# A change to a kernel

A Trainium2 kernel in Tile. Each change is traced through the code before it is run; then its result is given, and at the end why.

## The inputs

From the reference program:

~~~python
D_MODEL = 1024
BATCH = 1
SEQ = 1024
DEPTH = 2
DEC_BATCH = 8
DEC_SEQ = 1
PAST_LEN = 1024
PAGE_SIZE = 128
N_META = 16
HEAD_DIM = 64
ATT_WIDTH = D_MODEL // 2
ATT_HEADS = ATT_WIDTH // HEAD_DIM
ATT_KV_HEADS = ATT_HEADS // 4
KV_WIDTH = ATT_KV_HEADS * HEAD_DIM
WINDOW = 128
ATT_BLOCK = 128
ROPE_THETA = 10000.0
S5_WIDTH = D_MODEL // 4
S5_GROUP_CH = 16
S5_GROUPS = S5_WIDTH // S5_GROUP_CH
S5_STATE = 64
SSD_WIDTH = D_MODEL // 4
SSD_HEAD_DIM = 64
SSD_HEADS = SSD_WIDTH // SSD_HEAD_DIM
SSD_GROUPS = 2
SSD_STATE = 64
SSD_CONV = 4
SSD_CHUNK = 128
SSD_CONV_DIM = SSD_WIDTH + 2 * SSD_GROUPS * SSD_STATE
MIX_WIDTH = ATT_WIDTH + S5_WIDTH + SSD_WIDTH
N_IN = ATT_WIDTH + 2 * KV_WIDTH + S5_WIDTH + SSD_WIDTH + SSD_CONV_DIM + SSD_HEADS
FFN_HIDDEN = ((8 * D_MODEL + 3 * 256 - 1) // (3 * 256)) * 256
NORM_EPS = 1e-6
kernel_name = "hymba_swa_s5_ssd_decoder_step"
F32 = jnp.float32
_first_inputs = setup_inputs
_narrow_inputs = setup_inputs
~~~

The reference program's inputs, by name, type and shape:

~~~text
x_prompt: float32 [1, 1024, 1024]
x_sample: float32 [8, 1, 1024]
cache_k: float32 [2, 8, 128, 2, 64]
cache_v: float32 [2, 8, 128, 2, 64]
state_s5_re: float32 [2, 8, 16, 64]
state_s5_im: float32 [2, 8, 16, 64]
state_ssd_conv: float32 [2, 8, 3, 512]
state_ssd: float32 [2, 8, 4, 64, 64]
meta_tokens: float32 [16, 1024]
ln1_g: float32 [2, 1024]
w_in: float32 [2, 1024, 1796]
attn_sinks: float32 [2, 8]
attn_out_g: float32 [2, 512]
s5_a_re: float32 [2, 16, 64]
s5_a_im: float32 [2, 16, 64]
s5_log_dt: float32 [2, 16]
s5_b_re: float32 [2, 16, 64, 16]
s5_b_im: float32 [2, 16, 64, 16]
s5_c_re: float32 [2, 16, 16, 64]
s5_c_im: float32 [2, 16, 16, 64]
s5_d: float32 [2, 256]
s5_glu_w: float32 [2, 256, 256]
s5_glu_b: float32 [2, 256]
s5_out_g: float32 [2, 256]
ssd_conv_w: float32 [2, 4, 512]
ssd_conv_b: float32 [2, 512]
ssd_dt_bias: float32 [2, 4]
ssd_a_log: float32 [2, 4]
ssd_d: float32 [2, 4]
ssd_norm_g: float32 [2, 256]
w_out: float32 [2, 1024, 1024]
ln2_g: float32 [2, 1024]
w_gate: float32 [2, 1024, 2816]
w_up: float32 [2, 1024, 2816]
w_down: float32 [2, 2816, 1024]
lnf_g: float32 [1024]
~~~

## The kernel

This version passes the check below. Parts that the changes do not touch are left out, as marked.

~~~python
import math
from contextlib import ExitStack
import concourse.bass as bass
import concourse.tile as tile
from concourse import mybir
F32 = mybir.dt.float32
F32R = mybir.dt.float32r
BF16 = mybir.dt.bfloat16
AF = mybir.ActivationFunctionType
ALU = mybir.AluOpType
AX = mybir.AxisListType
PSUM = bass.MemoryType.PSUM
DRAM = bass.MemoryType.DRAM
D = 1024
NMETA = 16
SEQ = 1024
NDEC = 8
NTOK = NMETA + SEQ + NDEC
DEPTH = 2
FH = 2816
NHID = FH // 128
TH = (528, 520)
T0 = (0, 528)
NPR = (528, 512)
CH = (((0, 264), (264, 528)), ((0, 264), (264, 520)))
CHN = (((16, 272), (272, 528)), CH[1])
NK8 = (66, 64)
HGROUPS = ((0, 8), (8, 16), (16, 22))
EPS = 1e-6
MT = ["xs0", "xs1", "B", "C", "dt", "u0", "u1", "k", "v", "q0", "q1", "q2", "q3", "z0", "z1"]
def build(ctx, tc, A):
    nc = tc.nc
    V, S, G, PE = nc.vector, nc.scalar, nc.gpsimd, nc.tensor
    cst = ctx.enter_context(tc.tile_pool(name="cst", bufs=1))
    hlp = ctx.enter_context(tc.tile_pool(name="hlp", bufs=8))
    hhp = ctx.enter_context(tc.tile_pool(name="hhp", bufs=8))
    wp = ctx.enter_context(tc.tile_pool(name="wp", bufs=3))
    stp = ctx.enter_context(tc.tile_pool(name="stp", bufs=3))
    ftp = ctx.enter_context(tc.tile_pool(name="ftp", bufs=2))
    slp = ctx.enter_context(tc.tile_pool(name="slp", bufs=28))
    smp = ctx.enter_context(tc.tile_pool(name="smp", bufs=16))
    kvp = ctx.enter_context(tc.tile_pool(name="kvp", bufs=1))
    big = ctx.enter_context(tc.tile_pool(name="big", bufs=2, space=PSUM))
    mxp = ctx.enter_context(tc.tile_pool(name="mxp", bufs=6, space=PSUM))
    drp = ctx.enter_context(tc.tile_pool(name="drp", bufs=1, space=DRAM))
    uid = [0]
    def nm(s):
        uid[0] += 1
        return f"{s}_{uid[0]}"
    lend = {"from": "s", "half": None, "psum": "o"}
    PSB = {"o": 3, "a": 3}
    def slot():
        if lend["from"] == "hl":
            t = lend["half"]
            if t is not None:
                lend["half"] = None
                return t
            t = hlp.tile([128, 2, 528], F32R, tag="hl", name=nm("hs"))
            lend["half"] = t[:, 1].bitcast(F32)
            return t[:, 0].bitcast(F32)
        return slp.tile([128, 528], F32, tag="s", name=nm("s"))
    def rounded2():
        if lend["from"] == "hl":
            t = hlp.tile([128, 2, 528], F32R, tag="hl", name=nm("hr"))
            return t[:, 0], t[:, 1]
        return [slp.tile([128, 528], F32R, tag="s", name=nm("r")) for _ in range(2)]
    def together(*jobs):
        alive = list(jobs)
        while alive:
            for job in list(alive):
                g, lend["from"], lend["psum"] = job
                if next(g, job) is job:
                    alive.remove(job)
        lend.update({"from": "s", "half": None, "psum": "o"})
    def steps(g, n):
        for _ in range(n):
            next(g, None)
    def one_by_one(*jobs):
        for g in jobs:
            together((g, "s", "o"))
    def small():
        return smp.tile([128, 64], F32, tag="m" + lend["psum"], name=nm("m"), bufs=8)
    def pbig():
        return big.tile([128, 512], F32, tag="b", name=nm("pb"))
    def pmx():
        return mxp.tile([128, 512], F32, tag="x" + lend["psum"], name=nm("px"), bufs=PSB[lend["psum"]])
    def dram(shape, s):
        return drp.tile(shape, F32, tag=nm("d" + s), name=nm("d" + s))
    def const(shape, s, dt=F32):
        return cst.tile(shape, dt, tag=nm("c" + s), name=nm("c" + s))
    def load(out, in_):
        nc.sync.dma_start(out=out, in_=in_)
    evn = [0]
    def evac(out, in_):
        evn[0] += 1
        if evn[0] % 2:
            S.copy(out, in_)
        else:
            V.tensor_copy(out, in_)
# ... lines 100 to 115 left out
    def load_consts():
        load(tri, A["tri"])
        load(kvsel, A["kvsel"])
        load(mask, A["mask"])
    def par(name, l=None):
        o, n = po[name]
        if l is None:
            return pk[:, o:o + n]
        n //= DEPTH
        return pk[:, o + l * n:o + (l + 1) * n]
    x = [None, None]
    def load_x(hf):
        x[hf] = [slp.tile([128, 528], F32, tag="s", name=nm("x")) for k in range(8)]
        for c0, c1 in CH[hf]:
            for k in range(8):
                load(x[hf][k][:, c0:c1], A["xt"][k, :, T0[hf] + c0:T0[hf] + c1])
    def weights(src, nk, parts=1):
        raw = wp.tile([128, 8, 128], F32, tag="wr", name=nm("wr"), bufs=2)
        with tc.high_priority(offset=3000):
            load(raw[:, 0:nk], src)
        wh = wp.tile([128, 8, 128], F32R, tag="wh", name=nm("wh"))
        wl = wp.tile([128, 8, 128], F32R, tag="wl", name=nm("wl"))
        cuts = [nk * i // parts for i in range(parts + 1)]
        for a, b in zip(cuts, cuts[1:]):
            S.copy(wh[:, a:b], raw[:, a:b])
        for a, b in zip(cuts, cuts[1:]):
            V.tensor_sub(wl[:, a:b], raw[:, a:b], wh[:, a:b].bitcast(F32))
        return wh, wl
    def weights_dt(l, mi):
        raw = wp.tile([128, 8, 128], F32, tag="wr", name=nm("wr"), bufs=2)
        with tc.high_priority(offset=3000):
            load(raw, A["w_in"][l, mi])
        wh = wp.tile([128, 8, 128], F32R, tag="wh", name=nm("wh"))
        S.copy(wh, raw)
        wl = wp.tile([128, 8, 128], F32R, tag="wl", name=nm("wl"))
        S.copy(wl, raw)
        V.tensor_sub(wl[:, :, 32:36], raw[:, :, 0:4], wh[:, :, 0:4].bitcast(F32))
        return wh, wl
    def split(dst, cols, src, eng=None):
        h, l = dst[:, 0, cols], dst[:, 1, cols]
        S.copy(h, src)
        (eng or V).tensor_sub(l, src, h.bitcast(F32))
    def mm3(ps, w, acts, c0, c1):
        wh, wl = w
        n = len(acts)
        for k in range(n):
            ah, al = acts[k][:, 0, c0:c1], acts[k][:, 1, c0:c1]
            PE.matmul(ps, wh[:, k, :], ah, start=(k == 0), stop=False)
            PE.matmul(ps, wh[:, k, :], al, start=False, stop=False)
            PE.matmul(ps, wl[:, k, :], ah, start=False, stop=(k == n - 1))
    def rstd_of(tiles, c0, c1, nfeat, scale2, out=None):
        n = c1 - c0
        acc = None
        for t in tiles:
            acc = add_square(acc, t[:, c0:c1], n)
        return rstd_sum(acc, n, scale2 / nfeat, out)
    def add_square(acc, t, n, eng=None):
        sq = ftp.tile([128, 264], F32, tag="sq", name=nm("sq"), bufs=4)
        S.activation(sq[:, :n], t, AF.Square)
        if acc is None:
            return sq
        (eng or G).tensor_tensor(acc[:, :n], acc[:, :n], sq[:, :n], ALU.add)
        return acc
    def rstd_sum(acc, n, scale, out=None):
        rs = ftp.tile([128, 264], F32, tag="rs", name=nm("rs")) if out is None else out
        S.copy(rs[:, :n], rstd_rows(acc, n, scale))
        return rs
    def rstd_diag(acc, n, scale):
        nb = -(-n // 128)
        w = n // nb
        ps = pmx()
        for j in range(nb):
            PE.matmul(ps[0:w, 504 + j:505 + j], acc[:, j * w:j * w + w], ones[:, 0:1], start=True, stop=True)
        sm = small()[0:w, 0:nb]
        S.activation(sm, ps[0:w, 504:504 + nb], AF.Sqrt, bias=epst[0:w, 0:1], scale=scale)
        V.reciprocal(sm, sm)
        dg = ftp.tile([128, 264], F32, tag="dg", name=nm("dg"))
        V.tensor_mul(dg[0:w, :n].rearrange("p (j q) -> p j q", j=nb), ident[0:w, 0:w].unsqueeze(1).to_broadcast([w, nb, w]),
                     sm.unsqueeze(2).to_broadcast([w, nb, w]))
        return w, dg
    def rstd_rows(acc, n, scale):
        w, dg = rstd_diag(acc, n, scale)
        ps = pmx()
        PE.matmul(ps[:, :n], ones[0:w, :], dg[0:w, :n], start=True, stop=True)
        return ps[:, :n]
    def norm_split(tiles, chunks, nfeat, gains, outs):
        for c0, c1 in chunks:
            n = c1 - c0
            rs = rstd_of(tiles, c0, c1, nfeat, 1.0)
            for i, t in enumerate(tiles):
                xn = ftp.tile([128, 264], F32, tag="xn", name=nm("xn"), bufs=4)
                V.scalar_tensor_tensor(xn[:, :n], t[:, c0:c1], gains[:, i:i + 1], rs[:, :n], ALU.mult, ALU.mult)
                split(outs[i], slice(c0, c1), xn[:, :n], G if i % 2 else V)
    def norm_inplace(tiles, chunks, nfeat, gains, scale2=1.0):
        for c0, c1 in chunks:
            n = c1 - c0
            rs = rstd_of(tiles, c0, c1, nfeat, scale2)
            for i, t in enumerate(tiles):
                V.scalar_tensor_tensor(t[:, c0:c1], t[:, c0:c1], gains[:, i:i + 1], rs[:, :n], ALU.mult, ALU.mult)
    def hl():
        return hlp.tile([128, 2, 528], F32R, tag="hl", name=nm("hl"))
    def hh():
        return hhp.tile([128, 2, 528], F32R, tag="hh", name=nm("hh"))
    def chunks_of(l, hf):
        return CH[hf] if l + 1 < DEPTH else CHN[hf]
    P = {}
    for l in range(DEPTH):
        for hf in range(2):
            T = TH[hf]
            for n_ in ("xs0", "xs1", "B", "C", "k", "v", "z0", "z1"):
                P[l, hf, n_] = dram([128, T], n_)
            P[l, hf, "dt"] = dram([4, T], "dt")
            P[l, hf, "u"] = dram([2, 128, 8 * NK8[hf]], "u")
            P[l, hf, "ud"] = dram([2, 128, NDEC], "ud")
            P[l, hf, "q"] = dram([4, 128, T], "q")
            P[l, hf, "mixa"] = dram([4, 128, T], "mixa")
            for j in range(4):
                P[l, hf, f"mix{j}"] = P[l, hf, "mixa"][j]
            for j in range(4, 8):
                P[l, hf, f"mix{j}"] = dram([128, T], "mix")
    def in_norm(l, hf, new):
        xn = [new() for _ in range(8)]
        g = par("ln1", l)
        rs = slot()
        for c0, c1 in CH[hf]:
            acc = None
            for k, t in enumerate(x[hf]):
                h, lo = xn[k][:, 0, c0:c1], xn[k][:, 1, c0:c1]
                S.activation(h, t[:, c0:c1], AF.Copy, scale=g[:, k:k + 1])
                V.scalar_tensor_tensor(lo, t[:, c0:c1], g[:, k:k + 1], h.bitcast(F32), ALU.mult, ALU.subtract)
                acc = add_square(acc, t[:, c0:c1], c1 - c0)
            rstd_sum(acc, c1 - c0, 1.0 / D, rs[:, c0:c1])
        return xn, rs
    def in_proj(l, hf, xr, early=False):
        xn, rs = xr
        bn = [0]
        T = TH[hf]
        nk = NK8[hf]
        for mi, name in enumerate(MT):
            w = weights(A["w_in"][l, mi], 8) if name != "dt" else weights_dt(l, mi)
            st = stp.tile([128, 528], F32, tag="st", name=nm("st"))
            for c0, c1 in CH[hf]:
                n = c1 - c0
                bn[0] += 1
                if early and bn[0] % 2:
                    ps = mxp.tile([128, 512], F32, tag="xa", name=nm("px"), bufs=PSB["a"])
                else:
                    ps = pbig()
                if name == "dt":
                    for k in range(8):
                        PE.matmul(ps[:, :n], w[1][:, k, :], xn[k][:, 0, c0:c1], start=(k == 0), stop=False)
                        PE.matmul(ps[:, :n], w[0][:, k, :], xn[k][:, 1, c0:c1], start=False, stop=(k == 7))
                    S.copy(st[0:4, c0:c1], ps[32:36, :n])
                    V.tensor_add(st[0:4, c0:c1], st[0:4, c0:c1], ps[0:4, :n])
                    V.tensor_mul(st[0:4, c0:c1], st[0:4, c0:c1], rs[0:4, c0:c1])
                    continue
                mm3(ps[:, :n], w, xn, c0, c1)
                if name[0] == "u":
                    e = min(c1, NPR[hf])
                    sv = st[:, 0:8 * nk].rearrange("p (s k) -> p k s", s=8)
                    by8 = lambda t: t.rearrange("p (k s) -> p k s", s=8)
                    V.tensor_mul(sv[:, c0 // 8:e // 8, :], by8(ps[:, :e - c0]), by8(rs[:, c0:e]))
                    if e < c1:
                        V.tensor_mul(st[:, e:c1], ps[:, e - c0:n], rs[:, e:c1])
                else:
                    V.tensor_mul(st[:, c0:c1], ps[:, :n], rs[:, c0:c1])
            with tc.high_priority(offset=3000):
                if name == "dt":
                    load(P[l, hf, "dt"], st[0:4, :T])
                elif name[0] == "u":
                    load(P[l, hf, "u"][int(name[1])], st[:, :8 * nk])
                    if T > 8 * nk:
                        load(P[l, hf, "ud"][int(name[1])], st[:, 8 * nk:T])
                elif name[0] == "q":
                    load(P[l, hf, "q"][int(name[1])], st[:, :T])
                else:
                    load(P[l, hf, name], st[:, :T])
            yield
    S5 = {}
    def s5_prep(l):
# ... lines 296 to 298 left out
        def t8():
            cnt[0] += 1
            return sc[:, cnt[0] - 1, :]
        def mul(a, b, o=None):
            o = t8() if o is None else o
            V.tensor_mul(o, a, b)
            return o
        def add(a, b, o=None):
            o = t8() if o is None else o
            V.tensor_add(o, a, b)
            return o
        def sub(a, b, o=None):
            o = t8() if o is None else o
            V.tensor_sub(o, a, b)
            return o
        def ts(a, s1, s2, o0, o1, o=None):
            o = t8() if o is None else o
            V.tensor_scalar(o, a, s1, s2, o0, o1)
            return o
        def stt(a, s, b, o0, o1, o=None):
            o = t8() if o is None else o
            V.scalar_tensor_tensor(o, a, s, b, o0, o1)
            return o
# ... lines 322 to 331 left out
        c1 = 6.28125
# ... lines 333 to 340 left out
        def horner(cs):
            q = t8()
            V.tensor_scalar_mul(q, z, cs[-1])
            for c in cs[-2::-1]:
                V.scalar_tensor_tensor(q, q, c, z, ALU.add, ALU.mult)
            return q
# ... lines 347 to 349 left out
        sh = stt(qs, 1.0, h, ALU.add, ALU.mult)
        ch = t8()
        V.tensor_scalar_add(ch, qc, 1.0)
        sp = stt(sh, 2.0, ch, ALU.mult, ALU.mult)
        cp = mul(sh, sh)
        V.tensor_scalar(cp, cp, -2.0, 1.0, ALU.mult, ALU.add)
        pw = cst.tile([128, 2, 9, 8], F32, tag=f"pw{l}", name=f"pw{l}")
# ... lines 357 to 363 left out
        def cmul(ar, ai, br, bi, orr, oi):
            mul(ar, br, t1)
            mul(ai, bi, t2)
            sub(t1, t2, orr)
            mul(ar, bi, t1)
            mul(ai, br, t2)
            add(t1, t2, oi)
# ... lines 371 to 384 left out
        V.reciprocal(den, den)
        xr = t8()
        V.tensor_scalar_add(xr, pr[1], -1.0)
        fr, fi = t8(), t8()
        mul(xr, are, t1)
        mul(pi[1], aim, t2)
        add(t1, t2, fr)
        mul(fr, den, fr)
        mul(pi[1], are, t1)
        mul(xr, aim, t2)
        sub(t1, t2, fi)
        mul(fi, den, fi)
# ... lines 397 to 404 left out
        def b16(t):
            return t.unsqueeze(2).to_broadcast([128, 8, 16])
# ... lines 407 to 443 left out
        r8 = cst.tile([128, 8], F32, tag=f"r8{l}", name=f"r8{l}")
# ... lines 445 to 474 left out
        for p in range(0, 8, 2):
# ... lines 476 to 479 left out
            def pb(e, t, n):
                return t[:, e, 0:n, p:p + 2].rearrange("p d a -> p a d")
            def pw_(e):
                return pb(e, pw, 9).unsqueeze(3).to_broadcast([128, 2, 9, 16])
            def cw_(t):
                return t[:, p:p + 2, :].unsqueeze(2).to_broadcast([128, 2, 9, 16])
            def pv_(e):
                return pb(e, rpw, 8).unsqueeze(2).to_broadcast([128, 2, 16, 8])
            def cv_(t):
                return t[:, p:p + 2, :].unsqueeze(3).to_broadcast([128, 2, 16, 8])
# ... lines 490 to 514 left out
            load(dV[p:p + 2].rearrange("a p e n -> p a e n"), vs[:, 0:512].rearrange("p (a e n) -> p a e n", a=2, e=2))
            if pk_ is None:
                pk_ = pmx()
            for a in range(2):
# ... lines 519 to 538 left out
    def s5(l, hf):
        tabs, tabr, dV, dW, dT, pw, r8 = S5[l]
        nk = NK8[hf]
        T = TH[hf]
# ... lines 543 to 548 left out
        if dec:
            s0 = kvp.tile([128, 2, 8, 8], F32, tag="s5st", name=nm("s5st"))
# ... lines 551 to 554 left out
            hn = kvp.tile([128, 2, 8, 8], F32, tag="s5hn", name=nm("s5hn"))
        car = kvp.tile([128, 2, 8], F32, tag=f"s5car{hf}", name=nm("s5car"))
        ys = []
        for r in range(2):
# ... lines 559 to 563 left out
            ut = kvp.tile([128, 8, 80], F32, tag="ut", name=nm("ut"))
# ... lines 565 to 576 left out
            def vmat(p, e, h):
                o = ((p % 2) * 2 + e) * 128 + 64 * h
                return vm[p // 2][:, o:o + 64]
            pre, pim = pmx(), pmx()
            for p in range(4):
                for e, ps in ((0, pre), (1, pim)):
                    for h in range(2):
                        PE.matmul(ps[64 * h:64 * h + 64, p * nu:(p + 1) * nu], vmat(p, e, h), uf[:, 2 * p + h, :],
                                  start=True, stop=True)
            pri = [ps[:, :4 * nu].rearrange("p (a k) -> p a k", a=4) for ps in (pre, pim)]
            prv, piv = [v[:, :, 0:nk] for v in pri]
            C_, S_ = tcv[:, 0, :, 0:nk], tcv[:, 1, :, 0:nk]
# ... lines 589 to 599 left out
            if dec:
                ab = [pw[:, e, 1, 4 * r:4 * r + 4].unsqueeze(2).to_broadcast([128, 4, 8]) for e in range(2)]
                st0 = [s0[:, e, 4 * r:4 * r + 4, :] for e in range(2)]
                q1, q2 = small(), small()
                q1, q2 = q1[:, 0:32].rearrange("p (a b) -> p a b", a=4), q2[:, 0:32].rearrange("p (a b) -> p a b", a=4)
                for e in range(2):
                    G.tensor_tensor(q1, ab[0], st0[e], ALU.mult)
                    G.tensor_tensor(q2, ab[1], st0[1 - e], ALU.mult)
                    G.tensor_tensor(q1, q1, q2, ALU.subtract if e == 0 else ALU.add)
# ... lines 609 to 655 left out
            if dec:
                yt2 = smp.tile([16, 8, 8], F32, tag="yd", name=nm("yd"), bufs=1)
# ... lines 658 to 681 left out
        Y = []
# ... lines 683 to 694 left out
        Z = [slot(), slot()]
# ... lines 696 to 715 left out
    def ssd(l, hf):
        T, NP = TH[hf], NPR[hf]
# ... lines 718 to 722 left out
        if dec:
            cst8 = kvp.tile([128, 4, 8, 3], F32, tag="cst8", name=nm("cst8"))
# ... lines 725 to 765 left out
        sm5 = kvp.tile([128, 9, 20], F32, tag="ssds", name=nm("ssds"), bufs=2)
# ... lines 767 to 830 left out
        for c0, nq, bi in blocks:
# ... lines 832 to 855 left out
            E = slot()
# ... lines 857 to 862 left out
            if hT is not None:
                pce = pmx()
                for r in range(2):
                    for g in range(2):
                        PE.matmul(pce[64 * g:64 * g + 64, r * nq:(r + 1) * nq],
                                  sel3[:, 4 * bi + 2 * g + r:4 * bi + 2 * g + r + 1].to_broadcast([96, 64]),
                                  cs3[:, 0:nq], start=True, stop=True)
                ce = slot()
                cz4 = ce[:, 0:4 * nq].rearrange("p (g r i) -> p g r i", g=2, r=2)
# ... lines 872 to 874 left out
            for t in range(2):
                py = pmx()
                for r in range(2):
                    o_ = py[64 * r:64 * r + 64, 0:nq]
                    PE.matmul(o_, xd_[0:nq, (2 * t + r) * 64:(2 * t + r) * 64 + 64],
                              E[0:nq, (2 * t + r) * nq:(2 * t + r + 1) * nq], start=True, stop=(hT is None))
                    if hT is not None:
                        PE.matmul(o_, hT[:, r, :], cz4[:, t, r, :], start=False, stop=True)
                V.scalar_tensor_tensor(yt[t][:, cols], X[t][:, cols], par("ssdd", l)[:, t:t + 1], py[:, 0:nq],
                                       ALU.mult, ALU.add)
            pst = pmx()
            for g in range(2):
                PE.matmul(pst[64 * g:64 * g + 64, 0:128], btok[:, 64 * g:64 * g + 64],
                          xd_[0:nq, 256 + 128 * g:256 + 128 * g + 128], start=True, stop=True)
            hN = kvp.tile([128, 2, 64], F32, tag="hT", name=nm("hT"), bufs=3)
            if hT is None:
                V.tensor_copy(hN.rearrange("p r d -> p (r d)"), pst[:, 0:128])
            else:
# ... lines 893 to 909 left out
        for t in range(2):
            load(P[l, hf, f"mix{6 + t}"], yt[t][:, :T])
    def ssd_dec(l, X, Bt, Ct, dt, dA, yt):
        NP = NPR[1]
# ... lines 914 to 916 left out
        bc = smp.tile([8, 256], F32, tag="bc", name=nm("bc"), bufs=1)
# ... lines 918 to 927 left out
        for h in range(2):
            for a in range(2):
                PE.matmul(pq[64 * h:64 * h + 64, 16 * a:16 * a + 16], ones[0:8, 0:64],
                          dd[0:8, (a * 2 + h) * 16:(a * 2 + h) * 16 + 16], start=True, stop=True)
        dx = small()
        S.activation(dx[:, 16:32], pq[:, 16:32], AF.Exp)
        for t in range(2):
            V.tensor_mul(dx[:, 8 * t:8 * t + 8], pq[:, 8 * t:8 * t + 8], X[t][:, NP:NP + 8])
        for t in range(2):
            hs, bb, cc = slot(), slot(), slot()
            h3 = hs[:, 0:512].rearrange("p (b n) -> p b n", b=8)
            b3 = bb[:, 0:512].rearrange("p (b n) -> p b n", b=8)
            c3 = cc[:, 0:512].rearrange("p (b n) -> p b n", b=8)
            load(hs[:, 0:512], A["ssdst"][l, t])
            load(b3, db[:, 64 * t:64 * t + 64].unsqueeze(0).to_broadcast([128, 8, 64]))
            load(c3, db[:, 128 + 64 * t:128 + 64 * t + 64].unsqueeze(0).to_broadcast([128, 8, 64]))
            V.tensor_mul(h3, h3, dx[:, 16 + 8 * t:24 + 8 * t].unsqueeze(2).to_broadcast([128, 8, 64]))
            V.tensor_mul(b3, b3, dx[:, 8 * t:8 * t + 8].unsqueeze(2).to_broadcast([128, 8, 64]))
            V.tensor_add(h3, h3, b3)
            load(A["o_ssds"][l, t], hs[:, 0:512])
            V.tensor_mul(c3, c3, h3)
            ysum = small()
# ... lines 950 to 953 left out
    def rows32(dst, src, cols):
        for a in range(2):
            for s in range(2):
                d0, s0 = a * 64 + s * 32, a * 64 + (1 - s) * 32
                yield d0, s0
    def attn(l, hf):
        T, NP = TH[hf], NPR[hf]
# ... lines 961 to 992 left out
        if hf == 0:
            vmeta = kvp.tile([16, 128], F32, tag="vmeta", name=nm("vmeta"))
# ... lines 995 to 997 left out
            kp = kvp.tile([128, 128], F32, tag="kvprev", name=nm("kvprev"))
# ... lines 999 to 1009 left out
        def finish(o_, c0, n):
# ... lines 1011 to 1015 left out
            w, dg = rstd_diag(sq, n, 1.0 / 512)
            def last():
                ps = pmx()
                PE.matmul(ps[:, :n], ones[0:w, :], dg[0:w, :n], start=True, stop=True)
                V.tensor_mul(ov, ov, ps[:, :n].unsqueeze(1).to_broadcast([128, 4, n]))
                load(P[l, hf, "mixa"][:, :, c0:c0 + n].rearrange("j p t -> p j t"), ov)
            ends.append(last)
        def rope(c0, nq):
            qa, qb = slot(), slot()
# ... lines 1025 to 1040 left out
        def geometry(c0, nq, bi):
            if hf == 0 and c0 == 0:
                return 0, 0, 16, 128
            if hf == 0 and bi == 0:
                return 16, 0, 144, 112
            return 128, c0 - 128 + off, 256, 0
        nskv = nsk[:, 0:8].rearrange("p (v j) -> p v j", v=2)
        def scores(blk, qav, jp):
            c0, nq, bi = blk
            nb, k0, nkk, m0 = geometry(*blk)
            sm = small()
            mxx, nmx, den, es, rc = [sm[0:nq, 4 * i:4 * i + 4] for i in range(5)]
# ... lines 1053 to 1055 left out
            for v in range(2):
# ... lines 1057 to 1060 left out
                for j in range(2):
# ... lines 1062 to 1064 left out
                    V.tensor_tensor_reduce(pv[:, j, :], psv[:, j, :], mask[0:nq, m0:m0 + nkk], 1.0, -3.0e38, ALU.add, ALU.max,
                                           mxx[:, 2 * v + j:2 * v + j + 1])
                ps_.append(pv)
            V.scalar_tensor_tensor(v22(nmx), v22(mxx), -0.125, sk, ALU.mult, ALU.min)
            V.tensor_sub(v22(es), v22(nmx), sk)
# ... lines 1070 to 1080 left out
        def values(blk, ps_, jp, po_):
            c0, nq, bi = blk
            nb, k0, nkk, m0 = geometry(*blk)
            pp, pc = [], []
            for kv in range(2):
                pt = pmx()
                for j2 in range(2):
                    pv = ps_[kv][:, j2, :]
                    if nb:
                        PE.transpose(pt[0:nb, j2 * nq:(j2 + 1) * nq], pv[:, 0:nb], ident[0:nq, 0:nq])
                    PE.transpose(pt[0:nq, (2 + j2) * nq:(3 + j2) * nq], pv[:, nb:nb + nq], ident[0:nq, 0:nq])
                pt_ = slot()
                if nb == nq:
                    S.copy(pt_[0:nq, 0:4 * nq], pt[0:nq, 0:4 * nq])
                else:
                    S.copy(pt_[0:nq, 2 * nq:4 * nq], pt[0:nq, 2 * nq:4 * nq])
                    if nb:
                        S.copy(pt_[0:nb, 0:2 * nq], pt[0:nb, 0:2 * nq])
                pp.append(pt_[0:nb, 0:2 * nq])
                pc.append(pt_[0:nq, 2 * nq:4 * nq])
            oo = [po_[64 * kv:64 * kv + 64, 2 * jp * nq:(2 * jp + 2) * nq] for kv in range(2)]
            ld = [slice(64 * kv, 64 * kv + 64) for kv in range(2)]
            if nb:
                vpre = vmeta if nb == 16 else vtok[:, (bi - 1) * 128:bi * 128] if bi > 0 else kvprev[l]
                for kv in range(2):
                    PE.matmul(oo[kv], vpre[:, ld[kv]], pp[kv], start=True, stop=False)
            vcur = vmeta if nb == 0 else vtok[:, bi * 128:bi * 128 + 128]
            for kv in range(2):
                PE.matmul(oo[kv], vcur[:, ld[kv]], pc[kv], start=not nb, stop=True)
            if jp == 1:
                o_ = slot()
                evac(o_[:, 0:4 * nq], po_[:, 0:4 * nq])
                finish(o_, c0, nq)
        todo, ends = [], []
        if dec:
            o8 = slot()
            attn_dec(l, cos, sin, kn[:, 0:8], vt, o8[:, 0:32].rearrange("p (j t) -> p j t", j=4))
            finish(o8, NP, NDEC)
        if l + 1 == DEPTH and hf == 0:
            blocks = blocks[1:]
        nxt = rope(blocks[0][0], blocks[0][1])
        for ib, blk in enumerate(blocks):
            qav = nxt
            po_ = None
            for jp in range(2):
                if jp == 1 and ib + 1 < len(blocks):
                    nxt = rope(blocks[ib + 1][0], blocks[ib + 1][1])
                ps_ = scores(blk, qav, jp)
                if ends:
                    ends.pop(0)()
                if todo:
                    values(*todo.pop(0))
                if po_ is None:
                    po_ = pmx()
                todo.append((blk, ps_, jp, po_))
                yield
        while todo:
            values(*todo.pop(0))
        for f in ends:
            f()
    def attn_dec(l, cos, sin, kn, vt, oT):
        NP = 512
        pq = P[l, 1, "q"]
        qd = smp.tile([128, 2, 4, 8], F32, tag="qd", name=nm("qd"), bufs=1)
# ... lines 1145 to 1156 left out
        ps = pmx()
        for hb in range(2):
            kc = slot()
            load(kc[:, 0:512].rearrange("p (b k) -> p b k", b=4), A["ckt"][l, :, 4 * hb:4 * hb + 4, :])
            for b in range(4):
                PE.matmul(ps[:, (4 * hb + b) * 8:(4 * hb + b) * 8 + 8], kc[:, b * 128:b * 128 + 128],
                          qz[:, (4 * hb + b) * 8:(4 * hb + b) * 8 + 8], start=True, stop=True)
        st_ = small()
        V.tensor_copy(st_, ps[:, 0:64])
# ... lines 1166 to 1169 left out
        PE.transpose(p2[0:64, 0:128], st_, ident)
        PE.matmul(p2[0:64, 128:129], pr_, ones[:, 0:1], start=True, stop=True)
        sm = small()
        mxx, nmx, den, es, rc, nsk = [sm[0:64, i:i + 1] for i in range(6)]
# ... lines 1174 to 1189 left out
        p4 = pmx()
        PE.matmul(p4[:, 0:64], kvsel, dg[0:64, :], start=True, stop=True)
        p5 = pmx()
        for hb in range(2):
            vc = slot()
            load(vc[:, 0:512].rearrange("p (b k) -> p b k", b=4), A["cv"][l, 4 * hb:4 * hb + 4].rearrange("b k d -> k b d"))
            for b in range(4):
                PE.matmul(p5[:, (4 * hb + b) * 8:(4 * hb + b) * 8 + 8], vc[:, b * 128:b * 128 + 128],
                          pT[:, (4 * hb + b) * 8:(4 * hb + b) * 8 + 8], start=True, stop=True)
        on = small()
        onv = on.rearrange("p (b v r) -> p b v r", b=8, v=2)
        vn = vt[:, 512:520].unsqueeze(2).to_broadcast([128, 8, 8])
        V.tensor_mul(on.rearrange("p (b x) -> p b x", b=8), p4[:, 0:64].rearrange("p (b x) -> p b x", b=8), vn)
        p5v = p5[:, 0:64].rearrange("p (b v r) -> p b v r", b=8, v=2)
        for kv in range(2):
            lo, hi = 64 * kv, 64 * kv + 64
            V.tensor_add(oT[lo:hi].rearrange("p r b -> p b r"), p5v[lo:hi, :, kv, :], onv[lo:hi, :, kv, :])
    def mixers(l, hf):
        one_by_one(ssd(l, hf), s5(l, hf))
        together((attn(l, hf), "s", "a"))
    def out_proj(l, hf):
        ch = chunks_of(l, hf)
        a, T = ch[0][0], TH[hf]
        mix = []
        for j in (4, 5, 6, 7, 0, 1, 2, 3):
            st = stp.tile([128, 528], F32, tag="st", name=nm("mo"))
            load(st[:, a:T], P[l, hf, f"mix{j}"][:, a:T])
            m = hl()
            if j < 4:
                h, lo, g = m[:, 0, a:T], m[:, 1, a:T], par("attg", l)[:, j:j + 1]
                S.activation(h, st[:, a:T], AF.Copy, scale=g)
                V.scalar_tensor_tensor(lo, st[:, a:T], g, h.bitcast(F32), ALU.mult, ALU.subtract)
            else:
                split(m, slice(a, T), st[:, a:T])
            mix.append(m)
        for m in range(8):
            w = weights(A["w_out"][l, m], 8)
            for c0, c1 in ch:
                n = c1 - c0
                ps = pbig()
                mm3(ps[:, :n], w, mix, c0, c1)
                V.tensor_add(x[hf][m][:, c0:c1], x[hf][m][:, c0:c1], ps[:, :n])
    def ffn_norm(l, hf):
        xn = [hl() for _ in range(8)]
        norm_split(x[hf], chunks_of(l, hf), D, par("ln2", l), xn)
        return xn
    def ffn_up(l, hf, xn, grp):
        hs = []
        for i in range(*grp):
            wg = weights(A["w_gate"][l, i], 8, 2)
            wu = weights(A["w_up"][l, i], 8, 2)
            ht = hh()
            for c0, c1 in chunks_of(l, hf):
                n = c1 - c0
                pg, pu = pbig(), pbig()
                mm3(pg[:, :n], wg, xn, c0, c1)
                mm3(pu[:, :n], wu, xn, c0, c1)
                with tc.high_priority(offset=3000):
                    th = ftp.tile([128, 264], F32, tag="th", name=nm("th"))
                    S.activation(th[:, :n], pg[:, :n], AF.Tanh, scale=0.5)
                    V.scalar_tensor_tensor(th[:, :n], th[:, :n], 1.0, pg[:, :n], ALU.add, ALU.mult)
                    V.scalar_tensor_tensor(th[:, :n], th[:, :n], 0.5, pu[:, :n], ALU.mult, ALU.mult)
                    split(ht, slice(c0, c1), th[:, :n])
            hs.append(ht)
        return hs
    def ffn_down(l, hf, hs, grp, ms=range(8)):
        g0, g1 = grp
        for m in ms:
            w = weights(A["w_down"][l, m, :, g0:g1, :], g1 - g0)
            for c0, c1 in chunks_of(l, hf):
                n = c1 - c0
                ps = pbig()
                mm3(ps[:, :n], w, hs, c0, c1)
                V.tensor_add(x[hf][m][:, c0:c1], x[hf][m][:, c0:c1], ps[:, :n])
    def ffn(l, hf, xn, between=None):
        for grp in HGROUPS:
            hs = ffn_up(l, hf, xn, grp)
            if between is not None and grp is HGROUPS[-1]:
                ffn_down(l, hf, hs, grp, range(4))
                between()
                ffn_down(l, hf, hs, grp, range(4, 8))
            elif (l, hf) == (DEPTH - 1, 1) and grp is HGROUPS[-1]:
                ffn_end(hs, grp)
            else:
                ffn_down(l, hf, hs, grp)
    def ffn_end(hs, grp):
        g0, g1 = grp
        l, hf = DEPTH - 1, 1
        acc = [None, None]
        for m in range(8):
            w = weights(A["w_down"][l, m, :, g0:g1, :], g1 - g0)
            for i, (c0, c1) in enumerate(CHN[hf]):
                n = c1 - c0
                ps = pbig()
                mm3(ps[:, :n], w, hs, c0, c1)
                t = x[hf][m][:, c0:c1]
                V.tensor_add(t, t, ps[:, :n])
                acc[i] = add_square(acc[i], t, n, V)
                S.activation(t, t, AF.Copy, scale=par("lnf")[:, m:m + 1])
        rs = [rstd_sum(acc[i], c1 - c0, 1.0 / D) for i, (c0, c1) in enumerate(CHN[hf])]
        for i, (c0, c1) in enumerate(CHN[hf]):
            for m in range(8):
                t = x[hf][m][:, c0:c1]
                (G if m % 3 == 2 else V).tensor_tensor(t, t, rs[i][:, :c1 - c0], ALU.mult)
                load(A["o_y"][m, :, T0[hf] + c0:T0[hf] + c1], t)
    def final(hf):
        for c0, c1 in CHN[hf]:
            n = c1 - c0
            final_out(hf, c0, c1, rstd_of(x[hf], c0, c1, D, 1.0))
    def final_out(hf, c0, c1, rs):
        for i in range(8):
            t = x[hf][i][:, c0:c1]
            V.scalar_tensor_tensor(t, t, par("lnf")[:, i:i + 1], rs[:, :c1 - c0], ALU.mult, ALU.mult)
            load(A["o_y"][i, :, T0[hf] + c0:T0[hf] + c1], t)
    load(pk, A["pack"])
    load(ident, A["ident"])
    load_x(0)
    for i in range(0, 96, 32):
        G.tensor_copy(sel3[i:i + 32], ident[i:i + 32, i:i + 32])
    na = in_norm(0, 0, hl)
    load_consts()
    ip, prep = in_proj(0, 0, na, True), s5_prep(0)
    steps(ip, 2)
    load_x(1)
    steps(prep, 3)
    steps(ip, 3)
    sd = ssd(0, 0)
    steps(prep, 3)
    steps(ip, 3)
    nb = in_norm(0, 1, hh)
    steps(prep, 9)
    steps(ip, 9)
    together((s5(0, 0), "s", "o"), (attn(0, 0), "hl", "a"), (sd, "s", "o"))
    one_by_one(in_proj(0, 1, nb))
    load_x(0)
    out_proj(0, 0)
    na = ffn_norm(0, 0)
    mixers(0, 1)
    one_by_one(s5_prep(1))
    ffn(0, 0, na)
    load_x(1)
    out_proj(0, 1)
    na = in_norm(1, 0, hh)
    one_by_one(in_proj(1, 0, na))
    nb = ffn_norm(0, 1)
    mixers(1, 0)
    ffn(0, 1, nb)
    nb = in_norm(1, 1, hh)
    out_proj(1, 0)
    one_by_one(in_proj(1, 1, nb))
    na = ffn_norm(1, 0)
    mixers(1, 1)
    for l in range(DEPTH):
        load(A["o_ko"][l], A["ck"][l, :, 1:128, :])
        load(A["o_vo"][l], A["cv"][l, :, 1:128, :])
    late = []
    def between():
        out_proj(1, 1)
        late.append(ffn_norm(1, 1))
    ffn(1, 0, na, between)
    final(0)
    ffn(1, 1, late[0])
PACK = [("ln1", 16), ("ln2", 16), ("lnf", 8), ("attg", 8), ("s5og", 4), ("ssdg", 4), ("glub", 4), ("s5d", 4),
        ("cw", 32), ("cb", 8), ("dtb", 8), ("alog", 8), ("ssdd", 4), ("sink", 16), ("sinkd", 2),
        ("are", 16), ("aim", 16), ("ldt", 16)]
PACK_OFF = {}
# ... lines 1356 to 1359 left out
NPACK = _o
_OUTS = {
# ... lines 1362 to 1368 left out
def _host(i):
# ... lines 1370 to 1375 left out
    hp = np.concatenate([np.concatenate([np.arange(64 * j, 64 * j + 64), np.arange(64 * (j + 4), 64 * (j + 4) + 64)])
                         for j in range(4)])
    cols = {"k": np.arange(512, 640), "v": np.arange(640, 768), "u0": np.arange(768, 896), "u1": np.arange(896, 1024),
            "z0": np.arange(1024, 1152), "z1": np.arange(1152, 1280), "xs0": np.arange(1280, 1408),
            "xs1": np.arange(1408, 1536), "B": np.arange(1536, 1664), "C": np.arange(1664, 1792),
            "dt": np.arange(1792, 1796)}
    for j in range(4):
        cols[f"q{j}"] = hp[128 * j:128 * j + 128]
    wcols = {n: i["w_in"][:, :, cols[n]] for n in MT}
    wcols["dt"] = np.concatenate([wcols["dt"], np.zeros((2, 1024, 124), f)], axis=2)
    def tiles(w, nm_):
        L, K_, M_ = w.shape
        return c(w.reshape(L, K_ // 128, 128, M_ // 128, 128).transpose(0, 3, 2, 1, 4))
    r["w_in"] = tiles(np.concatenate([wcols[n] for n in MT], axis=2), 0)
    wo = np.concatenate([i["w_out"][:, 512:], i["w_out"][:, hp]], axis=1)
    r["w_out"] = tiles(wo, 0)
    r["w_gate"] = tiles(i["w_gate"], 0)
    r["w_up"] = tiles(i["w_up"], 0)
    r["w_down"] = tiles(i["w_down"], 0)
    r["gluw"] = c(i["s5_glu_w"].reshape(2, 2, 128, 256))
    P = {}
    def feat(a, n):
        return a.reshape(a.shape[0], n, 128).transpose(2, 0, 1)
# ... lines 1399 to 1413 left out
    sd = np.tile(i["attn_sinks"], (1, 16)).T
    P["sinkd"] = sd
    def gn(a):
        a = a.reshape((2, 8, 2, 64) + a.shape[3:])
        a = np.moveaxis(a, (2, 3), (0, 1))
        return a.reshape((128, 2, 8) + a.shape[4:])
# ... lines 1420 to 1450 left out
def kernel(**inputs):
    import numpy as np
    import concourse.bacc as _bacc
    from concourse.bass_utils import run_bass_kernel_spmd as _run
    i = {k: np.asarray(v) for k, v in inputs.items()}
    arrays = _host(i)
    nc = _bacc.Bacc("TRN2", target_bir_lowering=False, num_devices=1)
    A = {}
    for name, a in arrays.items():
        A[name] = nc.dram_tensor(name, a.shape, mybir.dt.from_np(a.dtype), kind="ExternalInput").ap()
    for name, shape in _OUTS.items():
        A[name] = nc.dram_tensor(name, shape, F32, kind="ExternalOutput").ap()
    with tile.TileContext(nc, schedule_with_timeline_sim=True) as tc:
        with ExitStack() as ctx:
            build(ctx, tc, A)
    o = _run(nc, [arrays], core_ids=[0]).results[0]
# ... lines 1467 to 1470 left out
    def kvp_(a):
        return c(a.transpose(0, 2, 1).reshape(2, 1, 128, 2, 64))
    def kvs(old, new):
        new = new.transpose(0, 2, 1)[:, :, None, :]
        return np.concatenate([old, new], axis=2).reshape(2, 8, 128, 2, 64)
    def s5p(a):
        return c(a.reshape(2, 2, 64, 8).transpose(0, 3, 1, 2).reshape(2, 1, 16, 64))
    def s5s(a):
        return c(a.reshape(2, 2, 64, 8, 8).transpose(0, 4, 3, 1, 2).reshape(2, 8, 16, 64))
# ... lines 1480 to 1490 left out
~~~

## The check

Each version is built for the chip and then run in the instruction-level simulator with its race detector on. The run must end, and the outputs must be finite and agree with the reference within bounds. A version can fail by a data race, a semaphore race, a deadlock, NaN or inf, wrong values, a read of memory that it has not written, or a refusal by the build. The simulator fills memory that was never written with NaN and refuses most reads of bytes that still belong to an earlier tile. Tile gives a tile its slot at its first write; tiles of one tag take their slots in the order in which the code first writes them, while other ready work may be reordered; a deadlock over slots is found when the kernel is built.

## Change 1, to the kernel above

~~~diff
--- before.py
+++ after.py
@@ -27,7 +27,7 @@
 NK8 = (66, 64)
 HGROUPS = ((0, 8), (8, 16), (16, 22))
 EPS = 1e-6
-MT = ["xs0", "xs1", "B", "C", "dt", "u0", "u1", "k", "v", "q0", "q1", "q2", "q3", "z0", "z1"]
+MT = 'u0 u1 k v q0 q1 q2 q3 xs0 xs1 B C dt z0 z1'.split()
 def build(ctx, tc, A):
     nc = tc.nc
     V, S, G, PE = nc.vector, nc.scalar, nc.gpsimd, nc.tensor
@@ -50,18 +50,20 @@
     lend = {"from": "s", "half": None, "psum": "o"}
     PSB = {"o": 3, "a": 3}
     def slot():
-        if lend["from"] == "hl":
+        if lend["from"] != "s":
             t = lend["half"]
             if t is not None:
                 lend["half"] = None
                 return t
-            t = hlp.tile([128, 2, 528], F32R, tag="hl", name=nm("hs"))
+            t = lent("hs")
             lend["half"] = t[:, 1].bitcast(F32)
             return t[:, 0].bitcast(F32)
         return slp.tile([128, 528], F32, tag="s", name=nm("s"))
+    def lent(s):
+        return (hlp if lend["from"] == "hl" else hhp).tile([128, 2, 528], F32R, tag=lend["from"], name=nm(s))
     def rounded2():
-        if lend["from"] == "hl":
-            t = hlp.tile([128, 2, 528], F32R, tag="hl", name=nm("hr"))
+        if lend["from"] != "s":
+            t = lent("hr")
             return t[:, 0], t[:, 1]
         return [slp.tile([128, 528], F32R, tag="s", name=nm("r")) for _ in range(2)]
     def together(*jobs):
@@ -72,9 +74,10 @@
                 if next(g, job) is job:
                     alive.remove(job)
         lend.update({"from": "s", "half": None, "psum": "o"})
-    def steps(g, n):
-        for _ in range(n):
-            next(g, None)
+    def step(g, source="s", psum="o"):
+        lend["from"], lend["psum"] = source, psum
+        next(g, None)
+        lend["from"], lend["psum"] = "s", "o"
     def one_by_one(*jobs):
         for g in jobs:
             together((g, "s", "o"))
@@ -155,14 +158,14 @@
         h, l = dst[:, 0, cols], dst[:, 1, cols]
         S.copy(h, src)
         (eng or V).tensor_sub(l, src, h.bitcast(F32))
-    def mm3(ps, w, acts, c0, c1):
+    def mm3(ps, w, acts, c0, c1, order=None):
         wh, wl = w
-        n = len(acts)
-        for k in range(n):
+        order = order or range(len(acts))
+        for k in order:
             ah, al = acts[k][:, 0, c0:c1], acts[k][:, 1, c0:c1]
-            PE.matmul(ps, wh[:, k, :], ah, start=(k == 0), stop=False)
+            PE.matmul(ps, wh[:, k, :], ah, start=(k == order[0]), stop=False)
             PE.matmul(ps, wh[:, k, :], al, start=False, stop=False)
-            PE.matmul(ps, wl[:, k, :], ah, start=False, stop=(k == n - 1))
+            PE.matmul(ps, wl[:, k, :], ah, start=False, stop=(k == order[-1]))
     def rstd_of(tiles, c0, c1, nfeat, scale2, out=None):
         n = c1 - c0
         acc = None
@@ -201,7 +204,8 @@
     def norm_split(tiles, chunks, nfeat, gains, outs):
         for c0, c1 in chunks:
             n = c1 - c0
-            rs = rstd_of(tiles, c0, c1, nfeat, 1.0)
+            with tc.high_priority(offset=3000):
+                rs = rstd_of(tiles, c0, c1, nfeat, 1.0)
             for i, t in enumerate(tiles):
                 xn = ftp.tile([128, 264], F32, tag="xn", name=nm("xn"), bufs=4)
                 V.scalar_tensor_tensor(xn[:, :n], t[:, c0:c1], gains[:, i:i + 1], rs[:, :n], ALU.mult, ALU.mult)
@@ -216,6 +220,7 @@
         return hlp.tile([128, 2, 528], F32R, tag="hl", name=nm("hl"))
     def hh():
         return hhp.tile([128, 2, 528], F32R, tag="hh", name=nm("hh"))
+    role = {"x": hl, "h": hh}
     def chunks_of(l, hf):
         return CH[hf] if l + 1 < DEPTH else CHN[hf]
     P = {}
@@ -246,7 +251,7 @@
                 acc = add_square(acc, t[:, c0:c1], c1 - c0)
             rstd_sum(acc, c1 - c0, 1.0 / D, rs[:, c0:c1])
         return xn, rs
-    def in_proj(l, hf, xr, early=False):
+    def in_proj(l, hf, xr, early=0):
         xn, rs = xr
         bn = [0]
         T = TH[hf]
@@ -257,7 +262,7 @@
             for c0, c1 in CH[hf]:
                 n = c1 - c0
                 bn[0] += 1
-                if early and bn[0] % 2:
+                if mi < early and bn[0] % 2:
                     ps = mxp.tile([128, 512], F32, tag="xa", name=nm("px"), bufs=PSB["a"])
                 else:
                     ps = pbig()
@@ -1207,30 +1212,36 @@
     def mixers(l, hf):
         one_by_one(ssd(l, hf), s5(l, hf))
         together((attn(l, hf), "s", "a"))
-    def out_proj(l, hf):
+    def out_proj(l, hf, seq=range(8), banks=None):
         ch = chunks_of(l, hf)
         a, T = ch[0][0], TH[hf]
-        mix = []
-        for j in (4, 5, 6, 7, 0, 1, 2, 3):
+        mix, bn, ws = [None] * 8, [0], {}
+        for i in seq:
+            j = (4, 5, 6, 7, 0, 1, 2, 3)[i]
             st = stp.tile([128, 528], F32, tag="st", name=nm("mo"))
             load(st[:, a:T], P[l, hf, f"mix{j}"][:, a:T])
-            m = hl()
+            m = role["x"]()
             if j < 4:
                 h, lo, g = m[:, 0, a:T], m[:, 1, a:T], par("attg", l)[:, j:j + 1]
                 S.activation(h, st[:, a:T], AF.Copy, scale=g)
                 V.scalar_tensor_tensor(lo, st[:, a:T], g, h.bitcast(F32), ALU.mult, ALU.subtract)
             else:
                 split(m, slice(a, T), st[:, a:T])
-            mix.append(m)
-        for m in range(8):
-            w = weights(A["w_out"][l, m], 8)
-            for c0, c1 in ch:
+            mix[i] = m
+        last = 6 if banks else 8
+        for m, c in [(m, c) for m in range(last) for c in ch] + [(m, c) for c in ch for m in range(last, 8)]:
+            if c is ch[0]:
+                ws[m] = weights(A["w_out"][l, m], 8)
+            w = ws[m]
+            for c0, c1 in (c,):
                 n = c1 - c0
-                ps = pbig()
-                mm3(ps[:, :n], w, mix, c0, c1)
+                tag = banks[bn[0] % len(banks)] if banks else "b"
+                bn[0] += 1
+                ps = pbig() if tag == "b" else mxp.tile([128, 512], F32, tag="x" + tag, name=nm("px"), bufs=PSB[tag])
+                mm3(ps[:, :n], w, mix, c0, c1, list(seq))
                 V.tensor_add(x[hf][m][:, c0:c1], x[hf][m][:, c0:c1], ps[:, :n])
     def ffn_norm(l, hf):
-        xn = [hl() for _ in range(8)]
+        xn = [role["x"]() for _ in range(8)]
         norm_split(x[hf], chunks_of(l, hf), D, par("ln2", l), xn)
         return xn
     def ffn_up(l, hf, xn, grp):
@@ -1238,7 +1249,7 @@
         for i in range(*grp):
             wg = weights(A["w_gate"][l, i], 8, 2)
             wu = weights(A["w_up"][l, i], 8, 2)
-            ht = hh()
+            ht = role["h"]()
             for c0, c1 in chunks_of(l, hf):
                 n = c1 - c0
                 pg, pu = pbig(), pbig()
@@ -1308,33 +1319,32 @@
         G.tensor_copy(sel3[i:i + 32], ident[i:i + 32, i:i + 32])
     na = in_norm(0, 0, hl)
     load_consts()
-    ip, prep = in_proj(0, 0, na, True), s5_prep(0)
-    steps(ip, 2)
-    load_x(1)
-    steps(prep, 3)
-    steps(ip, 3)
-    sd = ssd(0, 0)
-    steps(prep, 3)
-    steps(ip, 3)
-    nb = in_norm(0, 1, hh)
-    steps(prep, 9)
-    steps(ip, 9)
-    together((s5(0, 0), "s", "o"), (attn(0, 0), "hl", "a"), (sd, "s", "o"))
+    ip, prep, at, sd = in_proj(0, 0, na, 6), s5_prep(0), attn(0, 0), ssd(0, 0)
+    todo = dict(i=(ip,), p=(prep,), a=(at, "hh", "a"), d=(sd,))
+    for c in "iixpppiiiiiippppiiiiiiippppppad":
+        if c == "x":
+            load_x(1)
+        else:
+            step(*todo[c])
+    nb = in_norm(0, 1, hl)
+    sv = s5(0, 0)
+    together((sv, "s", "o"), (at, "hh", "a"), (sd, "s", "o"))
     one_by_one(in_proj(0, 1, nb))
     load_x(0)
-    out_proj(0, 0)
+    out_proj(0, 0, (0, 1, 4, 5, 6, 7, 2, 3), "bao")
+    role.update(x=hh, h=hl)
     na = ffn_norm(0, 0)
     mixers(0, 1)
     one_by_one(s5_prep(1))
     ffn(0, 0, na)
     load_x(1)
     out_proj(0, 1)
-    na = in_norm(1, 0, hh)
+    na = in_norm(1, 0, hl)
     one_by_one(in_proj(1, 0, na))
     nb = ffn_norm(0, 1)
     mixers(1, 0)
     ffn(0, 1, nb)
-    nb = in_norm(1, 1, hh)
+    nb = in_norm(1, 1, hl)
     out_proj(1, 0)
     one_by_one(in_proj(1, 1, nb))
     na = ffn_norm(1, 0)
~~~

### Trace

1. Hunks in order.
   - `MT` order: index into `A["w_in"]`.
   - `slot`, `lent`, `rounded2`: tags "hl" or "hh", chosen by `lend["from"]`.
   - `step` replaces `steps`.
   - `mm3` gains `order`: start/stop flags.
   - `norm_split`: the rstd part goes at high priority (tags sq, dg, rs, mo, xo).
   - `role` table: hl/hh.
   - `in_proj`: `early` becomes a count; tag xa.
   - `out_proj`: `seq`, `banks`, weights in `ws`, tags b/xa/xo.
   - `ffn_norm`, `ffn_up`: use `role`.
   - Driver: a step string; hl and hh swapped.

2. `MT`. Does a weight tile meet the wrong name? The kernel reads `A["w_in"][l, mi]` by `enumerate(MT)`, and the host builds `r["w_in"]` by `np.concatenate([wcols[n] for n in MT], axis=2)`. Both follow the same list. The split string has 8 + 5 + 2 = 15 names, the same set as before. "dt" is at index 12 and is recognised by name, and its zero padding to 128 columns is also by name. Scratch tensors `P` are keyed by name.

3. `early=6`. Names u0 to q1 take xa on odd `bn` and `pbig` otherwise; from index 6 on all take `pbig`. Each ps is consumed in its own iteration, so at most one or two are live. "dt" has `mi` = 12 and uses `pbig`, as one bank of 264 columns.

4. The string "iixpppiiiiiippppiiiiiiippppppad". The i count is 2 + 6 + 7 = 15. `in_proj` yields after each of 15 names, and its loads into `P` are issued before the yield. So all P entries of (0,0) that `in_proj` writes are written in program order before "a" and "d". The p count is 3 + 4 + 6 = 13, where the old driver called 15 times with a default. The old i total was 2 + 3 + 3 + 9 = 17 for 15 needed, so the old totals had slack. How many yields `s5_prep` has is in left-out lines; printed lines show nothing that needs a fourteenth call.

5. Lent halves. "a" runs `step(at, "hh", "a")`. A half may remain in `lend["half"]` afterwards. Can another generator take it? `step` and the jobs with "s" skip that branch, since `if lend["from"] != "s"` is false for them. `in_norm(0, 1, hl)` calls `slot()` with "s". The next user is `at` inside `together`, which is the rightful owner. The pairing sequence of `attn` is therefore that of the old code, in pool `hhp` with tag "hh" and 8 tiles of the same shape.

6. hl and hh liveness in program order, 8 each.
   - `in_norm(0,0,hl)`: 8 hl, dead after the fifteenth i.
   - `at`: hh, nothing else there yet.
   - `in_norm(0,1,hl)`: 8 hl, dead after `in_proj(0,1)`.
   - `out_proj(0,0)` before the role update: `role["x"]` is hl, 8 tiles; fits.
   - `ffn_norm(0,0)`: hh, after `at` ended.
   - `ffn(0,0)`: `ht` in hl, groups 8, 8, 6; mix dead.
   - `out_proj(0,1)`: hh. `in_norm(1,0,hl)`: hl, dead after `in_proj(1,0)`. `ffn_norm(0,1)`: hh, held through `mixers(1,0)`. `ffn(0,1)`: hl.
   - `in_norm(1,1,hl)`: 8 hl, then `out_proj(1,0)`: hh. `in_proj(1,1)` frees hl. `ffn_norm(1,0)`: hh. `ffn(1,0)`: hl.
   - `between()`: 6 hl hidden tiles live, `out_proj(1,1)` takes 8 hh after the last `ffn_up` has read `na`; `ffn_norm(1,1)` takes 8 hh after mix.
   
   Had the update come one line earlier, mix would sit in hh and `ffn_norm` too, also sequentially. No point holds more than 8.

7. The "s" tag, 28 slots. `ssd` now takes its first step while x[1] (8) is still unread by `in_norm(0,1)`. Is there room? `mixers(1,0)` runs `ssd` of the same half with x[0] and x[1] both live (16), so `ssd` alone peaks at 12 or less, and `s5` at 12 or less likewise. At "d": 8 + 12, then 1 for `rs`, gives 21. x[0] is dead after `in_norm(0,0)`, being reloaded later. In `together`: 12 + 12 + 1 = 25. The count stays under 28.

8. Tags mo and xo while `sd` is suspended. `in_norm(0,1)` needs one small and up to two pmx at a time (diag, then rows). This hangs only if `sd` keeps two xo banks across its first yield. The printed `ssd` uses pce, py and pst inside a block and drains each there; where its yields stand is left out. The same `sd` was interleaved with `s5`, which wants `pre, pim` together, so a held pair would already be hard to fit, though the phase now differs by one step. No printed line of `ssd` holds a bank over a yield. The printed kvp tags (s5st, s5hn, s5car, ut; cst8, ssds, hT; vmeta, kvprev) are not shared between the three generators.

9. `mm3` with order (0,1,4,5,6,7,2,3). `start=(k == order[0])` fires at k = 0 only, and `stop` on the `wl` matmul at k = 3, issued last. The Trainium skill's PSUM page says the first matmul of a group must clear the written bits of its bank; k = 0 is first. `mix[i] = m` places j = (4,5,6,7,0,1,2,3)[i] at i, so `acts[k]` meets `wh[:, k]` as before. All eight indices are in `seq`, so no None remains. With `order=None`, `range(n)` is truthy and indexable for n = 8 or 6.

10. `out_proj` loops. With banks, last = 6: (0,c0),(0,c1) … (5,c1), then (6,c0),(7,c0),(6,c1),(7,c1). `c is ch[0]` is true for the first chunk of each m, so `ws[6]` and `ws[7]` exist before c1. Two wh and two wl are live against 3 buffers; raw tiles end at the split. Without banks the second list is empty and the old order returns. Each (m, c) occurs once. Bank tags run b, xa, xo, b, …; `PSB` has "a" and "o", and "b" goes to `pbig`. Pool totals stay 2 + 3 + 3 = 8 banks, one whole bank per tile, so no two groups share a bank. The tile dependencies order each `tensor_add` against its matmuls.

11. High priority around `rstd_of`. Could an early rstd seize a slot needed by earlier code? Tiles of a tag are first written in code order, so xo, mo, sq and dg of later code come after those of earlier code. The squares read x, which depends on the residual adds. Only ready work moves. With program-order liveness within bounds, no cycle forms.

12. Operands. `lent` tiles reach `slot()` as bitcast F32 and `rounded2` as F32R, as with hl. `G` gains no PSUM operand. Reads of `P[0,0,...]` and `mask` in the moved first steps come after the loads in code.

13. Weighing. The left-out parts that matter are the number of yields in `s5_prep` and the yield positions in `ssd`; neither shows a fault in print. The riskiest new access is the first step of `attn` on hh and `ssd` on "s" before `in_norm(0,1)`; it is closed by the 15 i steps and the count of 21 of 28. The reordered accumulation is closed by `start=(k == order[0])`. The forecast is that the version passes.

Verdict before the run: it passes the check (chance of passing: 88 in 100).

### Result

The version passed the check.

## Why change 1 passed

A near version produced NaN or inf:

~~~text
NonfiniteError: dv_36_110 has 67584 nan elements, 100%
~~~

From that version to this one (the hunks that bear on the fault; 8 others are left out):

~~~diff
--- before.py
+++ after.py
@@ -28,5 +28,5 @@
 HGROUPS = ((0, 8), (8, 16), (16, 22))
 EPS = 1e-6
-MT = 'xs0 xs1 B C dt k v q0 q1 q2 q3 u0 u1 z0 z1'.split()
+MT = 'u0 u1 k v q0 q1 q2 q3 xs0 xs1 B C dt z0 z1'.split()
 def build(ctx, tc, A):
     nc = tc.nc
@@ -1317,5 +1322,5 @@
     ip, prep, at, sd = in_proj(0, 0, na, 6), s5_prep(0), attn(0, 0), ssd(0, 0)
     todo = dict(i=(ip,), p=(prep,), a=(at, "hh", "a"), d=(sd,))
-    for c in "iixpppiiiipppppppppppppppaiaiaiaiaiaiaiaiaiiii":
+    for c in "iixpppiiiiiippppiiiiiiippppppad":
         if c == "x":
             load_x(1)
~~~

The place most easily broken is the first step of `attn(0, 0)`, now taken before `together`. The projections reach attention only through the DRAM tiles `P[l, hf, name]`, and `in_proj` writes one name per yield. `"iixpppiiiiiippppiiiiiiippppppad"` has 2 + 6 + 7 = 15 `i` before `a` and `d`. `MT` has 15 names, so v, all q and everything `ssd` may want are stored before either generator starts.

The near version ran `"iixpppiiiippp…paiai…"`: 2 + 4 = 6 `i` before the first `a`. With its `MT`, `'xs0 xs1 B C dt k v …'`, those six stored xs0, xs1, B, C, dt and k. v is index 6, the seventh. `attn` was traced ahead of the store of v, so its load came first in program order. Tile orders accesses as the code issues them and so kept the early read early.

The message fits: `dv_36_110` carries the name made by `nm("d" + s)` for "v". Its 67584 elements are 128 × 528, the shape of `P[0, 0, "v"]`, 100% NaN because nothing had been written. The rule that memory never written is filled with NaN comes from the check. The load in `attn` is left out, so the exact reader is likely rather than named.

On a chip. No chip run of this version is shown, and a pass in the simulator leaves that open.

The trace in hindsight. The forecast was right. Step 4 decided it: 15 `i` steps for 15 names before `a` and `d`, with the stores issued before each yield. That is the property the near version lacks. One detail of step 8 is false: `in_norm(0, 1)` never needs two `pmx` banks at a time, since `rstd_rows` writes its bank only after `dg` is built from `sm`, and by then the bank of `rstd_diag` has been read. One free xo bank is enough, so it would hang only if `sd` held all three. The conclusion of the step does not change.

Some steps rested on left-out lines. Step 4 left open whether 13 calls finish `s5_prep`; the pass settles that they suffice. Step 8 said `ssd` "drains each there", but the use of `pce` and the yields of `ssd` are not printed; the pass shows only that no bank deadlock arose. Step 7's bound of 12 slots was inferred from `mixers(1,0)` with 16 x tiles live, not counted from `slot()` calls; the pass settles that the slots suffice. The swap of hl and hh in step 6 recounts correctly.

To carry over. When generators are stepped by a hand-written schedule and pass data through DRAM tiles, count the producer's steps before the consumer's first step and match them against the producer's name order, since Tile keeps a read that is issued before its write as an early read.
